# A change to a kernel

A Trainium2 kernel in Tile. Each change is traced through the code before it is run; then its result is given, and at the end why.

## The inputs

From the reference program:

~~~python
D_MODEL = 1024
BATCH = 1
SEQ = 256
DEPTH = 2
HEAD_DIM = 64
ATTN_WIDTH = D_MODEL
N_Q_HEADS = ATTN_WIDTH // HEAD_DIM
N_KV_HEADS = N_Q_HEADS // 4
Q_PER_KV = N_Q_HEADS // N_KV_HEADS
KV_WIDTH = N_KV_HEADS * HEAD_DIM
WINDOW = 128
ATTN_BLOCK = 128
D_INNER = D_MODEL
SSM_HEAD_DIM = 64
N_SSM_HEADS = D_INNER // SSM_HEAD_DIM
N_SSM_GROUPS = 2
SSM_HEADS_PER_GROUP = N_SSM_HEADS // N_SSM_GROUPS
D_STATE = 128
CONV_WIDTH = 4
CHUNK = 128
CONV_CH = D_INNER + 2 * N_SSM_GROUPS * D_STATE
MIX_WIDTH = ATTN_WIDTH + D_INNER
IN_SPLITS = tuple(int(s) for s in np.cumsum([ATTN_WIDTH, KV_WIDTH, KV_WIDTH, ATTN_WIDTH, D_INNER, CONV_CH]))
IN_WIDTH = IN_SPLITS[-1] + N_SSM_HEADS
DEEPNORM_ALPHA = (2.0 * DEPTH) ** 0.25
DEEPNORM_BETA = (8.0 * DEPTH) ** -0.25
LN_EPS = 1e-5
RMS_EPS = 1e-5
DEPTH_2 = 1
GRID_W = 64
EPS = 1e-6
D_CONV = 1024
CONV_WIDTH_2 = 3
N_HEADS = 8
N_KV_HEADS_2 = 2
HEAD_DIM_2 = 128
AXIS_DIM = HEAD_DIM_2 // 2
ROPE_THETA = 10000.0
Q_BLOCK = 128
def setup_inputs(seed=0):
    out = dict(first_inputs(seed))
    for name, value in second_inputs(seed + 1).items():
        if name != "x":
            out[name + "_2"] = value
    for name, value in third_inputs(seed + 2).items():
        if name != "x":
            out[name + "_3"] = value
    return out
def setup_inputs(seed=0):
    import zlib
    import numpy as np
    out = dict(_drawn_inputs(seed))
    spreads = {}
    factors = {'conv_b': 3.544,
     'ssm_norm_w': 3.882,
     'sinks': 4.005,
     'q_norm_g_2': 8.0,
     'k_norm_g_2': 8.0,
     'b_ada_3': 7.264,
     'norm_w_3': 7.271,
     'q_lora_norm_w_3': 8.0,
     'kv_lora_norm_w_3': 8.0,
     'w_uq_3': 3.139,
     'qn_nope_a_3': 8.0,
     'qn_rope_a_3': 8.0,
     'kn_nope_a_3': 8.0,
     'kn_rope_a_3': 8.0,
     'qn_b_3': 8.0,
     'kn_b_3': 8.0}
    for name, (base, spread) in spreads.items():
        noise = np.random.default_rng([zlib.crc32(name.encode()), seed]).standard_normal(out[name].shape)
        drawn = base * np.exp(spread * noise) if base else spread * noise
        out[name] = __import__('jax').numpy.asarray(drawn.astype(out[name].dtype))
    for name, factor in factors.items():
        out[name] = (out[name] * factor).astype(out[name].dtype)
    return out
~~~

## The kernel

This version passes the check below. Parts that the changes do not touch are left out, as marked.

~~~python
import math
from contextlib import ExitStack
from itertools import chain, cycle, islice, zip_longest
import numpy as np
import concourse.bass as bass
import concourse.tile as tile
from concourse import mybir
F32 = mybir.dt.float32
F32R = mybir.dt.float32r
I32 = mybir.dt.int32
AF = mybir.ActivationFunctionType
ALU = mybir.AluOpType
AX = mybir.AxisListType.X
PSUM = bass.MemoryType.PSUM
P = 128
T = 256
D = 1024
NT = T // P
NK = D // P
ALPHA = 4.0 ** 0.25
NEG = 1.0e30
GR = 2048
# ... lines 23 to 34 left out
        self.parts, self.off, self.kt, self.at = [], {}, {}, 0
    def add(self, name, w, nkt, ncols):
        k, n = w.shape
        self.kt[name] = k // P
# ... lines 39 to 72 left out
def consts():
# ... lines 74 to 76 left out
    c.parts.append(np.eye(P, dtype=f)); c.off["ident"] = (c.n, P); c.n += P
# ... lines 78 to 85 left out
    c.parts.append(np.tile(np.arange(1, 33, dtype=f), (P, 1))); c.off["iota"] = (c.n, 32); c.n += 32
    c.parts.append(np.tile(np.arange(8, 0, -1, dtype=f), (P, 1))); c.off["down"] = (c.n, 8); c.n += 8
# ... lines 88 to 116 left out
def pack_block2(L, a):
# ... lines 118 to 152 left out
    w2 = f("w2").reshape(16, 4, 4, P, 2, 512).transpose(0, 4, 2, 3, 1, 5)
# ... lines 154 to 158 left out
def pack_block3(L, a):
# ... lines 160 to 201 left out
    half = np.zeros((P, 2), np.float32)
# ... lines 203 to 206 left out
class Net:
    def __init__(self, tc, L, ap, ctx, tags, raw_bufs=3, half_bufs=3, ahead=2):
        self.tc, self.nc, self.L, self.ap = tc, tc.nc, L, ap
        self.const = ctx.enter_context(tc.tile_pool(name="const", bufs=1))
# ... lines 211 to 214 left out
        self.stream = "n"
# ... lines 216 to 242 left out
    def sm(self, shape, name, dt=F32):
        n = int(np.prod(shape[1:]))
        for size, bufs in ((16, 12), (64, 10 if self.stream == "s" else 4), (160, 1)):
            if n <= size:
                return self.cut(self.act.tile([P, size], dt, name=name, tag=f"{self.stream}{size}", bufs=bufs), shape)
        raise ValueError(shape)
    def tl(self, tag, shape, name, dt=F32):
        size, bufs = self.tags[tag]
        return self.cut(self.act.tile([P, size], dt, name=name, tag=tag, bufs=bufs), shape)
    def a8(self, name, tag, dt=F32):
# ... lines 253 to 268 left out
    def slot(self, tag, name, dt=F32):
# ... lines 270 to 272 left out
    def raw(self, off, n):
        t = self.slot("raw", "raw")
        src = bass.AP(tensor=self.ap["wd"].tensor, offset=self.ap["wd"].offset + off, ap=[[n, P], [1, n]])
# ... lines 276 to 280 left out
    def halves(self, names):
        nc = self.nc
        for name in names:
            extra = list(self.extra.get(name, ()))
            left = self.count(name)
            for off, k0, nk, c0, ncol in self.L.pk.off[name]:
                t = self.raw(off, nk * ncol)
                step = GR // 2 // ncol
                for s0 in range(0, nk, step):
# ... lines 290 to 294 left out
                    src = t[:, s0 * ncol:s1 * ncol]
# ... lines 296 to 315 left out
    def dense_f(self, name, x, evict, side=iter(()), every=1):
# ... lines 317 to 320 left out
        for i, (k0, nk, c0, ncol, wh, wl) in enumerate(self.weights(name)):
            for j in range(0, ncol, 256):
# ... lines 323 to 326 left out
                for m in range(nm):
                    cs = slice(j + m * P, j + m * P + P)
                    for kk in range(nk):
                        kt = k0 + kk
# ... lines 331 to 340 left out
    def dense_t(self, name, x, nkt, evict, head=0, tail=0, done=None, side=iter(())):
        ps = {}
        parts = []
        total = self.count(name)
        for i, part in enumerate(self.weights(name)):
            parts.append(part)
            next(side, None)
            if i + 1 < head or total - tail < i + 1 < total:
                continue
            if len(parts) == 1:
                self.rows_part(parts, range(NT), x, nkt, evict, ps)
            else:
                for t in range(NT):
                    self.rows_part(parts, (t,), x, nkt, evict, ps)
                    if done and i + 1 == total:
                        done(t)
            parts = []
    def rows_part(self, parts, tiles, x, nkt, evict, ps):
        nc = self.nc
        for k0, nk, c0, ncol, wh, wl in parts:
            step = min(512, ncol)
            for kk in range(nk):
                kt = k0 + kk
# ... lines 364 to 399 left out
    def kt(self, t):
        return t.rearrange("p (k t) -> p k t", t=T)
    def rstd(self, v, shape, name, scale=1.0):
        V = self.nc.vector
# ... lines 404 to 416 left out
        V.scalar_tensor_tensor(y, t, 5.0, y, op0=ALU.add, op1=ALU.mult)
# ... lines 418 to 439 left out
    def x_tile(self, rows, t, x, gain=None, bias=None):
        nc, V = self.nc, self.nc.vector
        xh, xl = x
        ts = slice(t * P, t * P + P)
        def ev(pv, k):
# ... lines 445 to 463 left out
    def rms_tile(self, rows, u, gain=None):
        nc, V = self.nc, self.nc.vector
        ss = self.sm([P, 1], "rmss")
        nc.scalar.activation(u, rows, AF.Square, accum_out=ss)
        V.tensor_scalar(ss, ss, 1.0 / D, 1e-6, op0=ALU.mult, op1=ALU.add)
        rs = self.rstd(ss, [P, 1], "rms")
# ... lines 470 to 476 left out
    def rms_half(self, rows, u, n, ss):
        nc, V = self.nc, self.nc.vector
        self.stream = "n"
        ns = slice(512 * n, 512 * n + 512)
        s = self.sm([P, 1], "rmss")
        nc.scalar.activation(u[:, ns], rows[:, ns], AF.Square, accum_out=s)
        if n == 0:
            V.tensor_scalar(s, s, 1.0 / D, 1e-6, op0=ALU.mult, op1=ALU.add)
            ss.append(s)
        else:
            V.scalar_tensor_tensor(s, s, 1.0 / D, ss[0], op0=ALU.mult, op1=ALU.add)
            rs = self.rstd(s, [P, 1], "rms")
            V.tensor_scalar(u, rows, rs, None, op0=ALU.mult)
            return rs
    def split(self, hi, lo, src, eng=None):
        self.nc.scalar.activation(hi, src, AF.Copy)
        (eng or self.nc.vector).tensor_tensor(lo, src, hi.bitcast(F32), op=ALU.subtract)
    def silu2(self, dst, src, z):
        self.nc.scalar.activation(src, z, AF.Tanh, scale=0.5)
        self.nc.vector.scalar_tensor_tensor(dst, src, 1.0, z, op0=ALU.add, op1=ALU.mult)
    def layer1(self, l, h, x, pre, nxt):
        nc = self.nc
        V = nc.vector
# ... lines 500 to 502 left out
        vt = self.tl("vt", S2, "vt")
# ... lines 504 to 532 left out
        kT = self.tl("kT", S2, "kT")
# ... lines 534 to 550 left out
        def ev_o(ps, t, c0, n):
            V.scalar_tensor_tensor(h[:, t, c0:c0 + n], h[:, t, c0:c0 + n], ALPHA, ps, op0=ALU.mult, op1=ALU.add)
        xo = lambda kt: (sh[:, kt], sl[:, kt]) if kt < 8 else (ah[:, kt - 8], al[:, kt - 8])
        def done(t):
# ... lines 555 to 563 left out
            rs = self.rstd(ve, [P, 1], "ln")
# ... lines 565 to 570 left out
    def attention1(self, l, qT, kT, vt, oT):
        nc, V = self.nc, self.nc.vector
        dist = self.c("dist")
        sink = self.row(f"sinks{l}")
        self.stream = "a"
        sink8 = self.sm([P, 16], "sink8")
        V.tensor_scalar(sink8, sink, 8.0, None, op0=ALU.mult)
# ... lines 578 to 594 left out
        def softmax(gp):
            s = S[gp]
            inv[gp] = self.sm([P, 2, 4, 2], "inv")
            for p in range(2):
# ... lines 599 to 612 left out
                for i in range(4):
                    for b, ks in KS:
                        nc.scalar.activation(s[p][:, i, ks], s[p][:, i, ks], AF.Exp, bias=nb[:, i, b:b + 1], scale=0.125,
                                             accum_out=sm[:, i, b:b + 1])
# ... lines 617 to 652 left out
        nc, V = self.nc, self.nc.vector
        row = self.row
        self.stream = "s"
# ... lines 656 to 660 left out
        V.scalar_tensor_tensor(dt, dtr, 0.0, lp, op0=ALU.max, op1=ALU.add)
# ... lines 662 to 674 left out
    def ssd_decays(self, acs, bcT, M4, Cs):
        nc, V = self.nc, self.nc.vector
# ... lines 677 to 685 left out
        for hq in range(4):
            M = M4[hq // 2][:, hq % 2]
            for c in range(NT):
# ... lines 689 to 697 left out
                V.tensor_tensor(M[:, c], M[:, c], cbm[:, 2 * c + hq // 2, None, :].to_broadcast([P, 4, P]), op=ALU.mult)
                if c == 1:
                    nc.scalar.activation(Cs[:, hq], pv, AF.Exp)
                    V.tensor_tensor(Cs[:, hq], Cs[:, hq], bcT[:, 2 + hq // 2, None, P:2 * P].to_broadcast([P, 4, P]),
                                    op=ALU.mult)
                yield
    def ssd(self, l, steps, M4, Cs, xsT, bcT):
        nc, V = self.nc, self.nc.vector
        dt, acs, dec = steps
        xdt = self.a8("xdt", "A3").rearrange("p (c d) -> p c d", c=NT)
        for c in range(NT):
            for q in range(2):
# ... lines 710 to 712 left out
                V.tensor_tensor(xdt[:, c, 512 * q:512 * q + 512].rearrange("p (h d) -> p h d", d=64),
                                ps.rearrange("p (h d) -> p h d", d=64),
                                dt[:, c, 8 * q:8 * q + 8, None].to_broadcast([P, 8, 64]), op=ALU.mult)
# ... lines 716 to 719 left out
        bt = self.tl("at", [P, 2, P], "bt")
        nc.scalar.activation(bt, pb[:, :256].rearrange("p (g n) -> p g n", g=2), AF.Copy)
        sT = self.tl("b4", [P, 1024], "sT")
        for g in range(2):
            xdd = self.tl("at", [P, 512], "xdd")
            gs = slice(512 * g, 512 * g + 512)
            V.tensor_tensor(xdd.rearrange("p (h d) -> p h d", d=64), xdt[:, 0, gs].rearrange("p (h d) -> p h d", d=64),
                            dec[:, 8 * g:8 * g + 8, None].to_broadcast([P, 8, 64]), op=ALU.mult)
# ... lines 728 to 748 left out
    def gated_norm(self, l, g, z2, sh, sl):
        nc, V = self.nc, self.nc.vector
        pr = self.mm("pr")
        prv = pr.rearrange("p (g t) -> p g t", g=2)
        for gg in range(2):
            sq = []
            for m in range(4 * gg, 4 * gg + 4, 2):
                V.tensor_tensor(g[:, m:m + 2], g[:, m:m + 2], z2[:, m:m + 2], op=ALU.mult)
                sq.append(self.tl("ev", [P, 2, T], "sq"))
# ... lines 758 to 761 left out
            self.stream = "n"
# ... lines 763 to 768 left out
            rs = self.rstd(ve, [P, 2], "gn", 0.5)
            for _ in range(GN[1]):
                yield
            for t in range(NT):
                nc.tensor.transpose(prv[:, gg, t * P:t * P + P], rs[:, t:t + 1].to_broadcast([P, P]), self.ident)
# ... lines 774 to 779 left out
    def block1(self, h, fill):
        nc, V = self.nc, self.nc.vector
        xt = self.kt(self.a8("xt", "A0"))
        x = self.new_x()
        for k in range(0, NK, 2):
# ... lines 785 to 789 left out
        for l in range(2):
            o, n = self.L.cols.off[f"cw{l}_0"]
            half = self.sm([P, 60], "cwh")
            V.tensor_scalar(half, self.colt[:, o:o + 60], 0.5, None, op0=ALU.mult)
            self.cwh = [half[:, 12 * j:12 * j + 12] for j in range(4)], half[:, 48:60]
            new = []
            def pre():
                gb = []
                for i in range(2):
                    gb.append(self.tl("b4", [P, D], "gb"))
                    nc.sync.dma_start(gb[i], self.ap["lngb"][l:l + 1, i * D:(i + 1) * D].to_broadcast([P, D]))
                new.append(self.new_x())
                if l == 1:
                    new.append(self.tl("bcT", [P, D], "n1g"))
                    nc.gpsimd.dma_start(new[1], self.ap["n1g"].to_broadcast([P, D]))
                return gb
            def nxt(t):
# ... lines 807 to 809 left out
                else:
                    u = self.tl("s4", [P, D], "un")
# ... lines 812 to 816 left out
    def mixer(self, h, x, done):
        nc, V = self.nc, self.nc.vector
# ... lines 819 to 823 left out
        xk = lambda kt: (x[0][:, kt], x[1][:, kt])
        kT = self.tl("kT", S2, "kT")
        vt = self.tl("vt", S2, "vt")
        kr = self.tl("b4", S2, "kr")
        def rope(dst, src):
            ps = self.aux()
            nc.tensor.matmul(ps, rot, src, start=True, stop=True)
            r = self.tl("at", S2, "rp")
            V.tensor_tensor(r, ps.rearrange("p (m t) -> p m t", m=2), sinT[:, None, :].to_broadcast(S2), op=ALU.mult)
            V.tensor_tensor(dst, src, cosT[:, None, :].to_broadcast(S2), op=ALU.mult)
            V.tensor_tensor(dst, dst, r, op=ALU.add)
        def ev_kv(ps, t, c0, n):
            nc.scalar.activation(kr[:, t], ps[:, 0:256], AF.Copy)
            nc.scalar.activation(vt[:, t], ps[:, 256:512], AF.Copy)
        self.dense_t("mkv", xk, NK, ev_kv, tail=4)
        self.stream = "s"
        ks = self.sm([P, 4], "kss")
        ksq = self.tl("ev", [P, P], "ksq")
        for t in range(NT):
            for j in range(2):
                nc.scalar.activation(ksq, kr[:, t, j * P:j * P + P], AF.Square, accum_out=ks[:, 2 * t + j:2 * t + j + 1])
# ... lines 845 to 853 left out
        k1 = self.tl("at", S2, "k1")
        nc.scalar.activation(k1, pkv, AF.Copy, scale=col("kng"))
        rope(kT, k1)
        qT = self.kt(self.a8("qT", "A0"))
        pq = self.po("pq")
        def ev_q(ps, m):
            sq = self.tl("ev", S2, "sqq")
            q1 = self.tl("at", S2, "q1")
            nc.scalar.activation(q1, ps, AF.Copy, scale=col("qng"))
# ... lines 863 to 874 left out
        self.stream = "s"
# ... lines 876 to 878 left out
        ah, al = self.kt(self.a8("ah", "A3", F32R)), self.kt(self.a8("al", "A4", F32R))
        side = self.attention2(qT, kT, vt, sc, ah, al)
        ch, cl = self.kt(self.a8("ch", "A5", F32R)), self.kt(self.a8("cl", "A6", F32R))
        for i in range(4):
            m0 = 2 * i
            cc = self.tl("ev", S2, "ccs")
            u = self.tl("ev", [P, 2, T + 2], "cvu")
            acc = self.tl("ev", S2, "cva")
# ... lines 887 to 893 left out
                    f = m0 + j
                    w = [col(f"mcw{k}")[:, f:f + 1] for k in range(3)]
                    V.tensor_scalar(acc[:, j], u[:, j, 1:T + 1], w[1], None, op0=ALU.mult)
                    V.scalar_tensor_tensor(acc[:, j], u[:, j, 0:T], w[0], acc[:, j], op0=ALU.mult, op1=ALU.add)
                    V.scalar_tensor_tensor(acc[:, j], u[:, j, 2:T + 2], w[2], acc[:, j], op0=ALU.mult, op1=ALU.add)
            def ev_cb(ps, m):
                V.tensor_tensor(acc, ps, acc, op=ALU.mult)
                self.split(ch[:, m0:m0 + 2], cl[:, m0:m0 + 2], acc)
            self.dense_f(f"mcc{i}", x, ev_cc, side)
# ... lines 903 to 914 stand in the diff
            ms = slice(m, m + 2)
            V.scalar_tensor_tensor(ga[:, ms], ga[:, ms], 1.0, ps, op0=ALU.add, op1=ALU.mult)
            V.tensor_tensor(gc[:, ms], gc[:, ms], ga[:, ms], op=ALU.add)
# ... lines 918 to 924 stand in the diff
        self.dense_t("mo", lambda kt: (mh[:, kt], ml[:, kt]), NK, ev_o, tail=self.half_bufs)
    def attention2(self, qT, kT, vt, sc, ah, al):
        nc, V = self.nc, self.nc.vector
        for kv in range(2):
            pr = self.a8("pr", ("A1", "A2")[kv]).rearrange("p (h t k) -> p h t k", h=4, t=NT)
            self.stream = "a"
            mx = self.sm([P, 4, 2], "mx")
            sm = self.sm([P, 4, 2], "sm")
            for i in range(4):
                hd = 4 * kv + i
                pv = self.aux().rearrange("p (t k) -> p t k", t=NT)
                for t in range(NT):
                    nc.tensor.matmul(pv[:, t], qT[:, hd, t * P:t * P + P], kT[:, kv], start=True, stop=True)
# ... lines 938 to 940 left out
                for t in range(NT):
                    nc.scalar.activation(pr[:, i, t], pv[:, t], AF.Exp, bias=mx[:, i, t:t + 1],
                                         scale=sc[:, 8 * t + hd:8 * t + hd + 1], accum_out=sm[:, i, t:t + 1])
# ... lines 944 to 949 left out
            for t in range(NT):
                o = self.po("o0")
                for b in range(NT):
# ... lines 953 to 955 left out
                    pt = self.tl("at", [P, 512], "pt")
                    nc.scalar.activation(pt, ps, AF.Copy)
                    nc.tensor.matmul(o, vt[:, b, kv * P:kv * P + P], pt, start=b == 0, stop=b == 1)
# ... lines 959 to 962 left out
                V.tensor_tensor(al[:, hs, ts], ov, ah[:, hs, ts].bitcast(F32), op=ALU.subtract)
    def first_max(self, x, mx, name):
        V = self.nc.vector
# ... lines 966 to 968 left out
        V.tensor_reduce(i, c, axis=AX, op=ALU.max)
        V.tensor_scalar(c, c, i, None, op0=ALU.is_equal)
        return c
    def route_start(self):
        wr = self.tl("bcT", [P, NK, 72], "wr")
        self.nc.gpsimd.dma_start(wr, self.ap["wr"])
        self.nc.vector.tensor_tensor(wr, wr, self.col("n2g")[:, :, None].to_broadcast([P, NK, 72]), op=ALU.mult)
        self.wr = wr
        self.A = self.tl("at", [P, NT, 64], "A")
        self.Wt = self.const.tile([P, NT, 64], F32, name="Wt")
        self.pos = self.const.tile([P, NT, 64], F32, name="pos")
    def logits(self, rows, n, pl):
        nc = self.nc
        def ev(pv, k):
            y = self.tl("ev", [P, 4, P], "uT")
            nc.scalar.activation(y, pv, AF.Copy)
            for j in range(4):
                f = k + j
                nc.tensor.matmul(pl[:, :72], y[:, j], self.wr[:, f], start=f == 0, stop=f == NK - 1)
        self.cols_of(rows, ev, slice(4 * n, 4 * n + 4))
    def places(self, t):
        nc, A = self.nc, self.A
        pp = self.aux("pp")
        if t:
# ... lines 993 to 1004 stand in the diff
        V.tensor_reduce(gm, gl, axis=AX, op=ALU.max)
        og = self.first_max(gl, gm, "og")
        e4 = self.tl("at", [P, 8, 8], "e4")
        sel = self.sm(s8, "sel")
        V.tensor_tensor(e4, lg[:, 8:72].rearrange("p (g e) -> p g e", g=8), og[:, :, None].to_broadcast([P, 8, 8]), op=ALU.mult)
        V.tensor_reduce(sel, e4.rearrange("p g e -> p e g"), axis=AX, op=ALU.add)
        v1 = self.sm([P, 1], "v1")
        v2 = self.sm([P, 1], "v2")
        V.tensor_reduce(v1, sel, axis=AX, op=ALU.max)
        o1 = self.first_max(sel, v1, "o1")
        s2 = self.sm(s8, "s2")
        V.scalar_tensor_tensor(s2, o1, -NEG, sel, op0=ALU.mult, op1=ALU.add)
        V.tensor_reduce(v2, s2, axis=AX, op=ALU.max)
# ... lines 1018 to 1046 stand in the diff
        W = self.tl("ev", [P, NT, 4, 32], "W")
        Sv = S.rearrange("p t e s -> p t (e s)")
        Wv = W.rearrange("p t e s -> p t (e s)")
        s3 = [P, 4, 32]
        px = [self.aux("px"), self.aux("px")]
        for t in range(NT):
            V.tensor_tensor(S[:, t], self.c("iota")[:, None, :].to_broadcast(s3), pos4[:, t, :, None].to_broadcast(s3),
                            op=ALU.is_equal)
            for k in range(NK):
                nc.tensor.matmul(px[k // 4][:, (k % 4) * P:(k % 4 + 1) * P], u[t][:, k * P:(k + 1) * P], Sv[:, t],
                                 start=t == 0 and k % 4 == 0, stop=t == 1, skip_group_check=True)
        for t in range(NT):
            V.tensor_tensor(W[:, t], S[:, t], w4[:, t, :, None].to_broadcast(s3), op=ALU.mult)
        xg = self.tl("b4", [P, NK, P], "xg")
        p1, p3 = self.mm("p1"), self.mm("p3")
        for k0 in range(0, NK, 4):
            for j in range(4):
                nc.scalar.activation(xg[:, k0 + j], px[k0 // 4][:, j * P:(j + 1) * P], AF.Copy,
                                     scale=self.col("n2g")[:, k0 + j:k0 + j + 1])
            for k in range(k0, k0 + 4):
                for w, ps in ((0, p1), (1, p3)):
                    raw = load(2 * k + w)
                    for e in range(4):
                        es = slice(32 * e, 32 * e + 32)
                        nc.tensor.matmul(ps[es], xg[:, k, es], raw[e], start=k == 0, stop=k == NK - 1,
# ... lines 1072 to 1075 left out
        wt = self.tl("ev", [P, T], "wt")
        V.tensor_copy(wt, pw[:, :T])
        hs = self.tl("at", [P, 512], "hs")
        nc.scalar.activation(hs, p1, AF.Silu)
        V.tensor_tensor(hs, hs, p3, op=ALU.mult)
# ... lines 1081 to 1083 left out
        hT = self.tl("at", [P, 4, P], "hT")
        V.tensor_copy(hT, ph.rearrange("p (f s) -> p f s", f=4))
        y = self.tl(ytag, [P, D], "y")
        for n in range(2):
            py = self.po("py")
            ns = slice(n * 512, (n + 1) * 512)
            for f in range(4):
                raw = load(16 + 4 * n + f)
                for e in range(4):
                    es = slice(32 * e, 32 * e + 32)
                    nc.tensor.matmul(py[es], hT[:, f, es], raw[e], start=f == 0, stop=f == 3,
# ... lines 1095 to 1106 left out
    def fetch(self, n):
        for _ in range(n):
            g, j = divmod(len(self.wm), 24)
            tags = next(self.wm_slots)
            self.wm.append(self.granule(self.ap["wm"][g, j], (tags,) if isinstance(tags, str) else tags))
    def granule(self, src, tags):
        out = []
        for tag in tags:
            n = min(4 - len(out), (self.tags[tag][0] if tag in self.tags else GR) // 512)
            t = self.tl(tag, [P, 512 * n], "wm") if tag in self.tags else self.slot(tag, "wm")
            self.nc.sync.dma_start(t, src[:, 512 * len(out):512 * (len(out) + n)])
            out += [t[:, 512 * i:512 * i + 512] for i in range(n)]
        return out
    def moe_block(self, h, u, last, done):
        pos, Wt = self.pos, self.Wt
        def load(g):
            def f(j):
                self.fetch(24 * g + j + 1 - len(self.wm))
# ... lines 1125 to 1128 left out
        for g in range(16):
            es = slice(4 * g, 4 * g + 4)
            self.stream = "n"
            self.moe_group(u, pos[:, :, es], Wt[:, :, es], load(g), h, done=done if g == 15 else None)
            if g == 0:
                self.fetch(AHEAD)
                self.moe_rest(u, pos, Wt, h)
    def moe_rest(self, u, pos, Wt, h):
        nc, V, tc = self.nc, self.nc.vector, self.tc
        pn = self.aux("pn")
        for t in range(NT):
            nc.tensor.matmul(pn[:, 0:64], self.ones, self.A[:, t], start=t == 0, stop=t == 1)
# ... lines 1141 to 1145 left out
        V.tensor_reduce(n, th, axis=AX, op=ALU.add)
# ... lines 1147 to 1151 left out
        with tc.For_i(0, rounds, 1):
            with tc.For_i(0, 16, 1) as g:
                def load(j):
                    src = self.ap["wm"][bass.ds(g, 1), j].rearrange("o p n -> (o p) n")
                    return self.granule(src, ("s4", "s4"))
# ... lines 1157 to 1160 left out
                V.tensor_copy(w4, Wt[:, :, es])
                self.moe_group(u, p4, w4, load, h, "b4")
            V.tensor_scalar(pos2, pos2, -32.0, None, op0=ALU.add)
    def ada(self):
        nc, V = self.nc, self.nc.vector
        ac = self.const.tile([P, P + 2 + 16], F32, name="ada_c")
        nc.sync.dma_start(ac, self.ap["ada_c"])
        sel, self.half, self.inv3 = ac[:, 0:P], ac[:, P:P + 2], ac[:, P + 2:P + 18]
# ... lines 1169 to 1173 left out
        for n in range(6):
            ps = self.mm("ada")
            if n >= 4:
                bias = self.tl("b4", [P, 512], "bias")
                nc.gpsimd.dma_start(bias, self.ap["bgate"][:, (n - 4) * 512:(n - 3) * 512].to_broadcast([P, 512]))
            for k0 in range(2):
                off, _, nk, _, ncol = self.L.pk.off["ada"][2 * n + k0]
                raw = self.raw(off, GR).rearrange("p (k c) -> p k c", k=4)
                if k0 == 0:
                    yield
                for j in range(4):
                    nc.tensor.matmul(ps[32 * j:32 * j + 32], cT[:, 4 * k0 + j:4 * k0 + j + 1].to_broadcast([P, 32]), raw[:, j],
                                     start=k0 == 0, stop=k0 == 1, tile_position=(0, 32 * j))
                yield
            part = self.tl("ev", [P, 512], "part")
# ... lines 1189 to 1199 left out
    def tables3(self):
        nc, V = self.nc, self.nc.vector
        self.stream = "s"
# ... lines 1203 to 1211 left out
        for b in (5, 13, 21, 29, 37):
            p_ = math.floor(rest * 2.0 ** b) / 2.0 ** b
            parts.append(p_)
# ... lines 1215 to 1218 left out
        for quarter, dst in ((0.25, self.cs3), (0.0, self.sn3)):
# ... lines 1220 to 1230 left out
            nc.scalar.activation(dst[:, :, 0:16], r, AF.Sin)
# ... lines 1232 to 1235 left out
        nc, V = self.nc, self.nc.vector
# ... lines 1237 to 1239 left out
        V.tensor_reduce(ss, sq, axis=AX, op=ALU.add)
        V.tensor_scalar(ss, ss, 1.0 / n, 1e-6, op0=ALU.mult, op1=ALU.add)
        return self.rstd(ss, [P, a, b], name)
    def rotate3(self, dst, x, tmp, heads):
        V = self.nc.vector
        sh, s2 = [P, NT, heads, 32], [P, NT, heads, 16]
        cs, sn = self.cs3[:, :, None, :], self.sn3[:, :, None, :]
        V.tensor_tensor(tmp[:, :, :, 0:16], x[:, :, :, 16:32], sn[:, :, :, 0:16].to_broadcast(s2), op=ALU.mult)
        V.tensor_tensor(tmp[:, :, :, 16:32], x[:, :, :, 0:16], sn[:, :, :, 16:32].to_broadcast(s2), op=ALU.mult)
        V.tensor_tensor(x, x, cs.to_broadcast(sh), op=ALU.mult)
        if list(dst.shape) == sh:
            V.tensor_tensor(dst, x, tmp, op=ALU.add)
        else:
            V.tensor_tensor(x, x, tmp, op=ALU.add)
            V.tensor_copy(dst, x.to_broadcast(list(dst.shape)))
    def attend3(self, kind, qT, kT, v, gate2, yh, yl, mask, qsc=None, cum=None):
        nc, V = self.nc, self.nc.vector
        S = {}
        KS = ((0, slice(0, P)), (1, slice(P, 3 * P)))
        scale = 1.0 / math.sqrt(96.0) if kind == "a" else 1.0
        def scores(hp):
            S[hp] = []
            pp = [self.aux(), self.aux()]
            for b, ks in KS:
                for p in range(2):
                    hs, i = (slice(0, 96), 2 * hp + p) if kind == "a" else (slice(64 * p, 64 * p + 64), hp)
                    nc.tensor.matmul(pp[p][:, ks], qT[hs, i, b * P:b * P + P], kT[hs, i, 0:ks.stop - ks.start], start=True,
                                     stop=True)
            for p in range(2):
                hd = 2 * hp + p
                self.stream = "a"
                s = self.tl("ev", [P, 384], "s3")
                mx = self.sm([P, 2], "mx3")
                sm = self.sm([P, 2], "sm3")
                if kind == "a":
                    V.tensor_tensor(s, pp[p][:, :384], mask, op=ALU.add)
                else:
                    pb = self.aux()
                    for t in range(NT):
                        nc.tensor.transpose(pb[:, t * P:t * P + P], cum[:, t, hd:hd + 1].to_broadcast([P, P]), self.ident)
                    for b, ks in KS:
                        V.scalar_tensor_tensor(s[:, ks], pb[:, 0:ks.stop - ks.start], cum[:, b, hd:hd + 1], mask[:, ks],
                                               op0=ALU.subtract, op1=ALU.add)
                        c = 8 * b + hd
                        V.scalar_tensor_tensor(s[:, ks], pp[p][:, ks], qsc[:, c:c + 1], s[:, ks], op0=ALU.mult,
                                               op1=ALU.subtract)
                for b, ks in KS:
                    V.tensor_reduce(mx[:, b:b + 1], s[:, ks], axis=AX, op=ALU.max)
                V.tensor_scalar(mx, mx, -scale, None, op0=ALU.mult)
                for b, ks in KS:
                    nc.scalar.activation(s[:, ks], s[:, ks], AF.Exp, bias=mx[:, b:b + 1], scale=scale,
                                         accum_out=sm[:, b:b + 1])
# ... lines 1292 to 1294 left out
                S[hp].append(s)
                yield
        def values(hp):
            pts = []
            for p in range(2):
# ... lines 1300 to 1302 left out
                pts.append(self.tl("at", [P, 384], "pt"))
# ... lines 1304 to 1310 left out
            y = self.tl("at", [P, T], "y3")
# ... lines 1312 to 1314 left out
        yield from scores(0)
        for hp in range(4):
            if hp < 3:
                yield from scores(hp + 1)
            yield from values(hp)
    def block3(self, h, x, out):
        nc, V = self.nc, self.nc.vector
        col, row = self.col, self.row
        S2 = [P, 2, T]
        xk = lambda kt: (x[0][:, kt], x[1][:, kt])
# ... lines 1325 to 1331 stand in the diff
        def ev_kvf(ps, t, c0, n):
            for dst, a, b in ((krf, 0, 40), (kb, 40, 552), (vb, 552, 1064)):
                lo, hi = max(a, c0), min(b, c0 + n)
                if lo < hi:
                    nc.scalar.activation(dst[:, t, lo - a:hi - a], ps[:, lo - c0:hi - c0], AF.Copy)
        self.dense_t("kvf", xk, NK, ev_kvf, head=4)
        q8, kv8 = self.a8("qkb", "A4"), self.a8("g3", "A5")
        qbT, kbT = (q8[:, 1024 * i:1024 * i + 1024].rearrange("p (m t) -> p m t", m=4) for i in range(2))
        gb, ga = (kv8[:, 1024 * i:1024 * i + 1024].rearrange("p (m t) -> p m t", m=4) for i in range(2))
        pq = self.po("pq")
        push, steps, flush = self.lag(self.lagn)
        def ev_qb(ps, m):
            sq = self.tl("ev", S2, "sqq")
            nc.scalar.activation(sq, ps, AF.Square)
            nc.scalar.activation(qbT[:, m:m + 2], ps, AF.Copy, scale=col("qnb"))
            def rest():
                for j in range(2):
                    for t in range(NT):
                        c = 8 * t + 2 * (m + j)
                        nc.tensor.matmul(pq[:, c:c + 2], sq[:, j, t * P:t * P + P], self.half, start=True, stop=True)
            push(rest)
        self.dense_f("qb", x, ev_qb, steps)
        lh, ll, lq = self.kt(self.a8("lh", "A0", F32R)), self.kt(self.a8("ll", "A1", F32R)), self.kt(self.a8("lq", "A2"))
        def ev_lora(ps, m):
            for j in range(ps.shape[1]):
# ... lines 1357 to 1359 left out
                nc.scalar.activation(lh[:, f], ps[:, j], AF.Copy, scale=g)
                V.scalar_tensor_tensor(ll[:, f], ps[:, j], g, lh[:, f].bitcast(F32), op0=ALU.mult, op1=ALU.subtract)
# ... lines 1362 to 1364 left out
        self.stream = "n"
# ... lines 1366 to 1377 left out
        for n, g in (("gb3", gb), ("ga3", ga)):
            self.dense_f(n, x, lambda ps, m, g=g: self.silu2(g[:, m:m + 2], self.tl("ev", S2, "zth"), ps))
        qsc, cum = self.fox
        y8 = self.a8("yb", "A6", F32R)
        yb = [y8[:, 1024 * i:1024 * i + 1024].rearrange("p (m t) -> p m t", m=4) for i in range(2)]
        side = self.attend3("b", qbT, kbT, vb, gb, *yb, masks["b"], qsc, cum)
        qa = self.tl("s4", [P, NT, 8, 96], "qa")
        ka = self.tl("s4", [P, NT, 8, 96], "ka")
        va = self.tl("bcT", [P, NT, 512], "va")
        def ev_uq(ps, t, c0, n):
            nc.scalar.activation(qa[:, t].rearrange("p h d -> p (h d)")[:, c0:c0 + n], ps, AF.Copy, scale=lr[:, t:t + 1])
        def ev_ukv(ps, t, c0, n):
            pv = ps.rearrange("p (h d) -> p h d", d=P)
            h0 = c0 // P
            nc.scalar.activation(ka[:, t, h0:h0 + 4, 0:64], pv[:, :, 0:64], AF.Copy, scale=lr[:, 2 + t:3 + t])
            nc.scalar.activation(va[:, t, 64 * h0:64 * h0 + 256].rearrange("p (h d) -> p h d", d=64), pv[:, :, 64:P],
                                 AF.Copy, scale=lr[:, 2 + t:3 + t])
        self.dense_t("uq", lambda kt: (lh[:, kt], ll[:, kt]), 3, ev_uq, side=side)
        self.dense_t("ukv", lambda kt: (lh[:, 3 + kt], ll[:, 3 + kt]), 2, ev_ukv, side=side)
        qaT, kaT = self.kt(self.a8("qaT", "A0")), self.kt(self.a8("kaT", "A1"))
        ya = [None, None]
        side = chain(side, self.mla_start(qa, ka, krf, qaT, kaT))
        mb = self.kt(self.a8("mb", "A3"))
        self.dense_f("mb3", x, lambda ps, m: nc.scalar.activation(mb[:, m:m + 2], ps, AF.Tanh, scale=0.5), side)
        self.drain(side)
        ma = self.kt(self.a8("ma", "A2"))
        y8 = self.a8("ya", "A4", F32R)
        ya = [y8[:, 1024 * i:1024 * i + 1024].rearrange("p (m t) -> p m t", m=4) for i in range(2)]
        side = self.attend3("a", qaT, kaT, va, ga, *ya, masks["a"])
        self.dense_f("ma3", x, lambda ps, m: nc.scalar.activation(ma[:, m:m + 2], ps, AF.Tanh, scale=0.5), side)
# ... lines 1408 to 1410 left out
        mh, ml = self.kt(self.a8("mh", "X", F32R)), self.kt(self.a8("ml", "Y", F32R))
        def ev_a(ps, m):
            ms = slice(m, m + 2)
            V.scalar_tensor_tensor(ma[:, ms], ma[:, ms], 1.0, ps, op0=ALU.add, op1=ALU.mult)
            V.tensor_tensor(ma[:, ms], ma[:, ms], mb[:, ms], op=ALU.add)
            nc.scalar.activation(mh[:, ms], ma[:, ms], AF.Copy, scale=0.5)
            V.scalar_tensor_tensor(ml[:, ms], ma[:, ms], 0.5, mh[:, ms].bitcast(F32), op0=ALU.mult, op1=ALU.subtract)
        self.dense_f("bra", ya, ev_a)
        def ev_o(ps, t, c0, n):
            y = self.tl("ev", [P, 512], "yo")
            V.tensor_tensor(y, ps, self.gate3[:, c0:c0 + n], op=ALU.mult)
            V.tensor_tensor(h[:, t, c0:c0 + n], h[:, t, c0:c0 + n], y, op=ALU.add)
            nc.sync.dma_start(out[:, t, c0:c0 + n], h[:, t, c0:c0 + n])
        self.dense_t("out3", lambda kt: (mh[:, kt], ml[:, kt]), NK, ev_o)
    def fox_start(self, krf, kb, kbT, pq):
        nc, V = self.nc, self.nc.vector
        self.stream = "s"
        lf = self.sm([P, NT, 8], "lf")
        le = self.sm([P, NT, 8], "le")
        cum = self.sm([P, NT, 8], "cum")
        V.tensor_tensor(lf, krf[:, :, 32:40], self.row("bf")[:, None, :].to_broadcast([P, NT, 8]), op=ALU.add)
        V.scalar_tensor_tensor(le, lf, -1.0, lf, op0=ALU.mult, op1=ALU.min)
        nc.scalar.activation(le, le, AF.Exp)
        lp = self.log1p_exp_neg(le, [P, NT, 8], "ls")
        V.scalar_tensor_tensor(lf, lf, 0.0, lp, op0=ALU.min, op1=ALU.subtract)
        yield
        sqk = self.a8("sq3", "A6")[:, :1536].rearrange("p (t h d) -> p t h d", t=NT, h=8)
        kb4 = kb.rearrange("p t (h d) -> p t h d", d=64)
        self.stream = "s"
        kbs = self.head_rstd(kb4, sqk[:, :, :, 0:64], 64, "kbs")
        V.tensor_tensor(kb4, kb4, kbs[:, :, :, None].to_broadcast([P, NT, 8, 64]), op=ALU.mult)
# ... lines 1442 to 1449 left out
        for m in range(0, 4, 2):
# ... lines 1451 to 1454 left out
            nc.scalar.activation(kbT[:, m:m + 2], pv, AF.Copy, scale=self.col("knb"))
            yield
        self.stream = "s"
# ... lines 1458 to 1461 left out
    def mla_start(self, qa, ka, krf, qaT, kaT):
        nc, V = self.nc, self.nc.vector
        row, col = self.row, self.col
        sqk = self.a8("sq3", "A2")[:, :1536].rearrange("p (t h d) -> p t h d", t=NT, h=8)
        rt = self.tl("at", [P, NT, 8, 32], "rt")
        s32 = [P, NT, 8, 32]
        for xa, wh in ((qa, "q"), (ka, "k")):
            self.stream = "s"
            ns = self.head_rstd(xa[:, :, :, 0:64], sqk[:, :, :, 0:64], 64, wh + "ns")
            V.tensor_tensor(xa[:, :, :, 0:64], xa[:, :, :, 0:64], ns[:, :, :, None].to_broadcast([P, NT, 8, 64]), op=ALU.mult)
            yield
        self.stream = "s"
        xr = qa[:, :, :, 64:96]
        rs = self.head_rstd(xr, sqk[:, :, :, 64:96], 32, "qrs")
        V.tensor_tensor(xr, xr, rs[:, :, :, None].to_broadcast(s32), op=ALU.mult)
        V.tensor_tensor(xr, xr, row("qnr")[:, None, None, :].to_broadcast(s32), op=ALU.mult)
        self.rotate3(xr, xr, rt, 8)
        yield
        self.stream = "s"
        k1 = krf[:, :, 0:32].rearrange("p t (o d) -> p t o d", o=1)
        rs = self.head_rstd(k1, rt[:, :, 0:1], 32, "krs")
        V.tensor_tensor(k1, k1, rs[:, :, :, None].to_broadcast([P, NT, 1, 32]), op=ALU.mult)
        V.tensor_tensor(k1, k1, row("knr")[:, None, None, :].to_broadcast([P, NT, 1, 32]), op=ALU.mult)
        self.rotate3(ka[:, :, :, 64:96], k1, rt[:, :, 0:1], 1)
        yield
        for xa, dst, g in ((qa, qaT, "q96"), (ka, kaT, "k96")):
            for hd in range(0, 8, 2):
# ... lines 1489 to 1492 left out
                nc.scalar.activation(dst[:96, hd:hd + 2], pv[:96], AF.Copy, scale=col(g)[:96])
                if hd % 4:
                    yield
def make_layout(a, blocks=(1, 2, 3)):
    L = Layout()
    L.pk, L.cols, L.rows, L.cst, L.big = Packer(), Cols(), Rows(), consts(), {}
    if 1 in blocks:
        x = np.asarray(a["x"])[0]
        L.big["xT"] = np.ascontiguousarray(x.T.reshape(NK, P, T).transpose(1, 0, 2))
        L.big["x"] = np.ascontiguousarray(x.reshape(NT, P, D).transpose(1, 0, 2))
        pack_block1(L, a)
    if 2 in blocks:
        pack_block2(L, a)
    if 3 in blocks:
        pack_block3(L, a)
    arrays = {"wd": L.pk.array(), "cols": L.cols.array(), "rows": L.rows.array(), "cst": L.cst.array(), **L.big}
    return L, arrays
TAGS = dict(kT=(512, 1), vt=(512, 1), bcT=(1024, 1), ev=(520, 6), at=(512, 6), b4=(1024, 2), s4=(1536, 2))
EXTRA = dict(wo0=("A1", "A2", "A5"), wo1=("A1", "A2", "A5"), mkv=("A0",), kvf=("A1",))
DENSE = ([f"{n}{l}" for l in range(2) for n in ("v", "bc", "xs", "k", "q", "zs", "za", "wo")]
# ... lines 1513 to 1518 stand in the diff
EARLY = ["E0", ("s4", "s4"), "A2", ("b4", "kT", "vt"), "A5", "A6", "A3", "A4", "A1", "half", "half", "half", "X", "Y", "raw", "raw", "raw"]
RING = [x for x in EARLY if isinstance(x, str)]
def build(tc, L, ap, out):
    with ExitStack() as ctx:
        net = Net(tc, L, ap, ctx, TAGS)
        net.extra = EXTRA
        h = net.const.tile([P, NT, D], F32, name="hres")
        net.plan(DENSE)
        ada = net.ada()
        net.moe_stream(EARLY, RING)
        def fill(l, t):
            net.drain(islice(ada, ADA[l][t]))
            if (l, t) == (0, 1):
                net.fetch(1)
# ... lines 1533 to 1539 stand in the diff
                    u = net.a8("un", "A0")
# ... lines 1541 to 1550 stand in the diff
        net.tables3()
        x3, un, ss = [], [], [[], []]
        def last():
            net.plan(DENSE3)
            net.prepare(3)
        def to_x3(t, n):
            if n == 0:
                if t == 0:
                    x3.extend(net.new_x())
                un.append(net.tl(("b4", "s4")[t], [P, D], "un"))
            net.rms_half(h[:, t], un[t], n, ss[t])
            if n == 1:
                net.x_tile(un[t], t, x3, net.wsc3, net.shift3)
        net.moe_block(h, u8, last, to_x3)
        net.block3(h, x3, out)
def kernel(**inputs):
# ... lines 1567 to 1571 left out
    for n, v in arrays.items():
        feed[f"in_{n}_dram"] = v
        ap[n] = nc.dram_tensor(f"in_{n}_dram", v.shape, mybir.dt.from_np(v.dtype), kind="ExternalInput").ap()
    out = nc.dram_tensor("out_0_dram", (P, NT, D), F32, kind="ExternalOutput").ap()
# ... lines 1576 to 1580 left out
~~~

## The check

Each version is built for the chip and then run in the instruction-level simulator with its race detector on. The run must end, and the outputs must be finite and agree with the reference within bounds. A version can fail by a data race, a semaphore race, a deadlock, NaN or inf, wrong values, a read of memory that it has not written, or a refusal by the build. The simulator fills memory that was never written with NaN and refuses most reads of bytes that still belong to an earlier tile. Tile gives a tile its slot at its first write; tiles of one tag take their slots in the order in which the code first writes them, while other ready work may be reordered; a deadlock over slots is found when the kernel is built.

## Change 1, to the kernel above

~~~diff
--- before.py
+++ after.py
@@ -903,12 +903,12 @@
             self.dense_f(f"mcx{i}", x, ev_cx, side)
             self.dense_f(f"mcb{i}", x, ev_cb, side)
         self.drain(side)
-        self.fetch(2)
+        self.fetch(FETCH[0])
         gc, ga = self.kt(self.a8("gc", "A0")), self.kt(self.a8("ga", "A1"))
         self.dense_f("mgc", x, lambda ps, m: nc.scalar.activation(gc[:, m:m + 2], ps, AF.Tanh, scale=0.5))
         self.dense_f("mco", (ch, cl), lambda ps, m: V.scalar_tensor_tensor(gc[:, m:m + 2], gc[:, m:m + 2], 1.0, ps,
                                                                            op0=ALU.add, op1=ALU.mult))
-        self.fetch(2)
+        self.fetch(FETCH[1])
         self.dense_f("mga", x, lambda ps, m: nc.scalar.activation(ga[:, m:m + 2], ps, AF.Tanh, scale=0.5))
         mh, ml = self.kt(self.a8("mh", "X", F32R)), self.kt(self.a8("ml", "Y", F32R))
         def ev_ao(ps, m):
@@ -918,7 +918,7 @@
             nc.scalar.activation(mh[:, ms], gc[:, ms], AF.Copy, scale=0.5)
             V.scalar_tensor_tensor(ml[:, ms], gc[:, ms], 0.5, mh[:, ms].bitcast(F32), op0=ALU.mult, op1=ALU.subtract)
         self.dense_f("mao", (ah, al), ev_ao)
-        self.fetch(3)
+        self.fetch(FETCH[2])
         def ev_o(ps, t, c0, n):
             V.tensor_tensor(h[:, t, c0:c0 + n], h[:, t, c0:c0 + n], ps, op=ALU.add)
             done(t, c0 // 512)
@@ -993,12 +993,11 @@
             nc.tensor.matmul(pp[:, 0:64], self.ones, A[:, 0], start=True, stop=False)
         nc.tensor.matmul(pp[:, 0:64], self.c("Us"), A[:, t], start=t == 0, stop=True)
         nc.vector.scalar_tensor_tensor(self.pos[:, t], pp[:, 0:64], 1.0, A[:, t], op0=ALU.add, op1=ALU.mult)
-    def route_tile(self, pl, rs, t):
-        nc, V = self.nc, self.nc.vector
-        A, Wt = self.A, self.Wt
+    def choose(self, pl, t):
+        V, A = self.nc.vector, self.A
         self.stream = "s"
         lg = self.tl("at", [P, 72], "lg")
-        V.tensor_scalar(lg, pl[:, :72], rs, None, op0=ALU.mult)
+        V.tensor_copy(lg, pl[:, :72])
         s8 = [P, 8]
         gl = lg[:, 0:8]
         gm = self.sm([P, 1], "gm")
@@ -1018,29 +1017,30 @@
         o2 = self.first_max(s2, v2, "o2")
         a8 = self.sm(s8, "a8s")
         V.tensor_tensor(a8, o1, o2, op=ALU.add)
-        place = lambda dst, src: V.tensor_tensor(dst[:, t].rearrange("p (g e) -> p g e", g=8),
-                                                 og[:, :, None].to_broadcast([P, 8, 8]),
-                                                 src[:, None, :].to_broadcast([P, 8, 8]), op=ALU.mult)
-        place(A, a8)
-        if t:
-            for i in range(NT):
-                self.places(i)
-        ge = self.sm(s8, "ge")
+        self.spread(A[:, t], og, a8)
+        return lg, gm, v1, v2, og, o1, o2
+    def spread(self, dst, og, src):
+        self.nc.vector.tensor_tensor(dst.rearrange("p (g e) -> p g e", g=8), og[:, :, None].to_broadcast([P, 8, 8]),
+                                     src[:, None, :].to_broadcast([P, 8, 8]), op=ALU.mult)
+    def weigh(self, rs, t, lg, gm, v1, v2, og, o1, o2):
+        nc, V = self.nc, self.nc.vector
+        self.stream = "s"
+        ge = self.sm([P, 8], "ge")
         pg = self.sm([P, 1], "pg")
-        V.tensor_scalar(ge, gl, gm, None, op0=ALU.subtract)
-        nc.scalar.activation(ge, ge, AF.Exp, accum_out=pg)
+        V.tensor_scalar(ge, lg[:, 0:8], gm, None, op0=ALU.subtract)
+        nc.scalar.activation(ge, ge, AF.Exp, scale=rs, accum_out=pg)
         V.reciprocal(pg, pg)
         w2 = self.sm([P, 1], "w2")
         w1 = self.sm([P, 1], "w1")
         V.tensor_tensor(w2, v2, v1, op=ALU.subtract)
-        nc.scalar.activation(w2, w2, AF.Exp)
+        nc.scalar.activation(w2, w2, AF.Exp, scale=rs)
         V.tensor_scalar(w1, w2, 1.0, None, op0=ALU.add)
         V.reciprocal(w1, w1)
         V.tensor_tensor(w1, w1, pg, op=ALU.mult)
         V.tensor_tensor(w2, w2, w1, op=ALU.mult)
         V.tensor_scalar(o1, o1, w1, None, op0=ALU.mult)
         V.scalar_tensor_tensor(o1, o2, w2, o1, op0=ALU.mult, op1=ALU.add)
-        place(Wt, o1)
+        self.spread(self.Wt[:, t], og, o1)
     def moe_group(self, u, pos4, w4, load, h, ytag="s4", done=None):
         nc, V = self.nc, self.nc.vector
         S = self.tl("ev", [P, NT, 4, 32], "S")
@@ -1325,7 +1325,7 @@
         masks = {}
         for i, (kind, tag) in enumerate((("a", "kT"), ("b", "vt"))):
             masks[kind] = self.tl(tag, [P, 384], "mask")
-            nc.gpsimd.dma_start(masks[kind], self.ap["mask3"][:, 384 * i:384 * i + 384])
+            nc.sync.dma_start(masks[kind], self.ap["mask3"][:, 384 * i:384 * i + 384])
         krf = self.sm([P, NT, 40], "krf")
         kb = self.tl("b4", [P, NT, 512], "kb")
         vb = self.tl("b4", [P, NT, 512], "vb")
@@ -1513,6 +1513,7 @@
          + ["mkv", "mq"] + [f"{n}{i}" for i in range(4) for n in ("mcc", "mcx", "mcb")] + ["mgc", "mco", "mga", "mao", "mo"])
 DENSE3 = (["kvf", "qb", "lora", "gb3", "ga3", "uq", "ukv", "mb3", "ma3", "brb", "bra", "out3"])
 SHARE = dict(bc=2, xs=2, k0=2, k1=2, q0=2, q1=2, uq=2, ukv=2, mb3=2)
+FETCH = (2, 2, 3)
 AHEAD = 2
 GN = (2, 0)
 ADA = ((4, 4), (5, 3))
@@ -1533,7 +1534,7 @@
         x = net.block1(h, fill)
         net.back = ada
         net.fetch(1)
-        u8, pls, ss2 = [], [], [[], []]
+        u8, pls, ss2, rs, chosen = [], [], [[], []], [], []
         def to_route(t, n):
             if n == 0:
                 if t == 0:
@@ -1541,10 +1542,15 @@
                     u8.extend([u[:, :D], u[:, D:]])
                     net.route_start()
                 pls.append(net.mm("pl"))
-            rs = net.rms_half(h[:, t], u8[t], n, ss2[t])
             net.logits(h[:, t], n, pls[t])
             if n == 1:
-                net.route_tile(pls[t], rs, t)
+                chosen.append(net.choose(pls[t], t))
+            rs.append(net.rms_half(h[:, t], u8[t], n, ss2[t]))
+            if n == 1 and t == 1:
+                for i in range(NT):
+                    net.places(i)
+                for i in range(NT):
+                    net.weigh(rs[2 * i + 1], i, *chosen[i])
         net.mixer(h, x, to_route)
         net.drain(net.back)
         net.fetch(len(EARLY) - len(net.wm))
~~~

### Trace

1. The hunks in order.
 - `mixer`: three `fetch` counts become `FETCH[0..2]`.
 - `route_tile` is cut into `choose`, `spread` and `weigh`. These touch tag "at" (`lg`, `e4`), the small "s" stream tiles from `sm`, PSUM tile `pl`, and `A`, `Wt`.
 - `lg` becomes an unscaled copy, and `rs` moves into the `scale=` operand of two Exp activations.
 - `block3`: the mask loads move from the gpsimd queue to the sync queue.
 - A constant `FETCH = (2, 2, 3)` is added.
 - `build`: lists `rs` and `chosen` are added; `logits` and `choose` now come before `rms_half`; `places` and `weigh` run for both tiles after tile 1.

2. `FETCH = (2, 2, 3)` is a module constant read at call time. It gives `fetch(2)`, `fetch(2)`, `fetch(3)`, the same literals as the removed lines. The granule order and slots are unaltered.

3. Mask loads: `nc.sync.dma_start(masks[kind], ...)` moves [P, 384] F32 from DRAM to SBUF. There is no cast and no accumulate, which the Trainium skill's DMA page ties to the GpSimd queue, and the page gives a simple load to Sync. Tile supplies the waits for `attend3`, which reads the tile through its handle. This is legal.

4. Is the mathematics the same? Before, `lg = pl * rs` with `rs` positive per row. Now `lg` is raw. Comparisons and maxima keep their order under a positive scale. `ge = exp(rs*(gl-gm))` and `w2 = exp(rs*(v2-v1))` equal the old values up to rounding. `s2 = o1*(-NEG)+sel` still pushes the first choice far down. The scale operand `rs` is a [P,1] SBUF value, which ScalarE takes as a per-partition pointer. Values hold.

5. Which `rs` is read? `rms_half` returns None for n == 0 and `rs` for n == 1. If the mixer's `done` is called as (0,0),(0,1),(1,0),(1,1) or with tiles interleaved by n, the list order differs. `weigh(rs[2 * i + 1], ...)` needs index 1 to be tile 0's n=1 entry. `dense_t` with a tail handles the last parts `for t in range(NT)`, each through `rows_part` over all tail parts, so tile 0's two halves precede tile 1's (the evict lines inside `rows_part` are left out). The indices fit that order.

6. Operation order in `to_route`: `logits` now precedes `rms_half`, and takes `h` rows, not `u8`. `pl` is finished by f == 7 in the n=1 call, and `choose` copies it afterwards. `rms_half` sets `self.stream = "n"`, while `choose` and `weigh` each set "s" themselves. No name is read before it is written.

7. Does the small-tile pool carry the longer lifetimes? `sm` gives any shape with at most 16 elements per partition the tag `f"{self.stream}{size}"`, here "s16", with `bufs` 12. `choose` allocates from it by name: `gm`, `sel`, `v1`, `v2`, `s2`, `a8`, plus what `first_max` makes three times (a returned `c` and a reduced `i`; their creation at lines 966 to 968 is left out). `c` is [P,8] and `i` is [P,1], so `sm` is the natural source, but this is not visible.

8. What stays live after `choose(…, 0)`? It returns `lg, gm, v1, v2, og, o1, o2`. All are kept in `chosen[0]`, and their last readers sit in `weigh`: `gm` at `V.tensor_scalar(ge, lg[:, 0:8], gm, ...)`, `v1` and `v2` at `V.tensor_tensor(w2, v2, v1, ...)`, `o2` at the second of the two lines forming the weighted mask, `o1` and `og` at the final `spread`. With `c` from `sm`, six "s16" slots are held: gm, v1, v2, og, o1, o2. The other temporaries (sel, s2, a8, three `i`) are released. Six of 12 slots are left at best, with nothing else of the tag held.

9. Now tile 1 by hand, starting from 6 held.
 - `gm`: 7.
 - `og` with its `i`: 9 at peak, then 8 when `i` goes.
 - `sel`: 9. `v1`: 10.
 - `o1` with its `i`: 12 at peak, then 11.
 - `s2`: its first write reads `sel` and `o1`, so the count is 12. After it `sel` is released: 11.
 - `v2`, reduced from `s2`: 12.
 - `first_max(s2, v2, "o2")` writes `c` while reading `s2` and `v2`. That is a 13th slot while all 12 are occupied: gm, v1, v2, og, o1, o2 of tile 0; gm, og, v1, o1, v2, s2 of tile 1.

10. Could the count at `o2` depend on the unseen lines? Suppose `c` reused something and slipped through. `a8` is then first written by `V.tensor_tensor(a8, o1, o2, op=ALU.add)` with all twelve kept values (six per tile) alive, so it is still the 13th. If `c` came instead from "at" or "ev" (6 buffers each), six masks kept in one of those tags would fill it: in "at" alongside `A` and two `lg`, in "ev" with `weigh` still to release them. The pressure moves but does not vanish.

11. Could something release a tile-0 slot early, by running `weigh` for tile 0 before tile 1's `choose` is done? The scheduler may reorder ready work, but first writes within one tag follow code order. `weigh` opens with `ge = self.sm([P, 8], "ge")` in "s16", first written after every "s16" tile of tile 1's `choose`. `gm`'s last read is the instruction that first writes `ge`. `v1`, `v2` are last read by the one that first writes `w2`; `o1`, `o2` wait on `w1`, `w2`; `og` is read by the `spread` of `o1`. None of the six can go before `ge` has its slot. `ge` stands behind tile 1's `o2` and `a8`, which stand behind a free slot. That closes a cycle.

12. In the earlier form, `route_tile(pls[t], rs, t)` consumed gm through o2 within the same call, so tile 0's values were gone before tile 1 needed slots. With about 16 allocations per call, of which few overlap, 12 slots sufficed.

13. Remaining places. Tag "at" holds `A`, `lg` of both tiles, and a passing `e4`: 4 of 6. The rms tiles are in "n16", so they neither help nor hurt. `places(i)` needs only `A[:, 0..1]` and `aux`, and its three matmul operands are unchanged. PSUM use: `pl` of each tile is released by the copy in `choose`.

14. Weighing. The hunks for `FETCH`, the masks, scaling and order all hold. The deciding fact is the lifetime extension across both tiles in a tag of 12 slots: twelve persistent values leave no room for the temporaries of the second `choose`, while their release depends on tiles first written later in the same tag. The cycle exists on every schedule and is met when the kernel is built, before any value can be wrong. The one unseen input is where `first_max` allocates. Forecast: a deadlock over slots of tag "s16".

Verdict before the run: it deadlocks (chance of passing: 5 in 100).

### Result

The version deadlocked.

~~~text
DeadlockException: Deadlock detected!
Tile wm_7541 (needed by I-7542, InstDMACopy from kernel.py::1117) is waiting for a slot of tag 'E0' of pool 'act' (bufs=1); all of that tag's slots are held by wm_2375.
Tile mask_11177 (needed by I-11178, InstDMACopy from kernel.py::1328) is waiting for a slot of tag 'kT' of pool 'act' (bufs=1); all of that tag's slots are held by wm_6090.
Tile wm_7547 (needed by I-7548, InstDMACopy from kernel.py::1117) is waiting for a slot of tag 'A2' of pool 'act' (bufs=1); all of that tag's slots are held by wm_6086.
Tile mask_11179 (needed by I-11180, InstDMACopy from kernel.py::1328) is waiting for a slot of tag 'vt' of pool 'act' (bufs=1); all of that tag's slots are held by wm_6092.
Tile wm_7553 (needed by I-7554, InstDMACopy from kernel.py::1117) is waiting for a slot of tag 'A5' of pool 'act' (bufs=1); all of that tag's slots are held by wm_6560.
Tile wm_7567 (needed by I-7568, InstDMACopy from kernel.py::1117) is waiting for a slot of tag 'A6' of pool 'act' (bufs=1); all of that tag's slots are held by wm_6562.
Tile o2c_7305 (needed by I-7307, InstTensorScalarPtr from kernel.py::968) is waiting for a slot of tag 's16' of pool 'act' (bufs=12); all of that tag's slots are held by gm_7191, gm_7283, o1c_7205, o1c_7297, o2c_7213, ogc_7193, ogc_7285, s2_7302, v1_7202, v1_7294, v2_7203, v2_7295.
Tile wm_7573 (needed by I-7574, InstDMACopy from kernel.py::1117) is waiting for a slot of tag 'A3' of pool 'act' (bufs=1); all of that tag's slots are held by wm_7042.
Tile wm_7579 (needed by I-7580, InstDMACopy from kernel.py::1117) is waiting for a slot of tag 'A4' of pool 'act' (bufs=1); all of that tag's slots are held by wm_7044.
Tile wm_7585 (needed by I-7586, InstDMACopy from kernel.py::1117) is waiting for a slot of tag 'A1' of pool 'act' (bufs=1); all of that tag's slots are held by wm_7046.
[cut]
~~~

## Trying a fix

Steps 9 and 11 found this: `o2c_7305` is the thirteenth "s16" tile against `bufs=12`, with tile 0's six values held for the late `weigh`. The message is cut. Weighing each tile before the next `choose` ends that hold without more SBUF, unlike added buffers.

~~~diff
--- before.py
+++ after.py
@@ -1535,5 +1535,5 @@
         net.back = ada
         net.fetch(1)
-        u8, pls, ss2, rs, chosen = [], [], [[], []], [], []
+        u8, pls, ss2 = [], [], [[], []]
         def to_route(t, n):
             if n == 0:
@@ -1545,11 +1545,11 @@
             net.logits(h[:, t], n, pls[t])
             if n == 1:
-                chosen.append(net.choose(pls[t], t))
-            rs.append(net.rms_half(h[:, t], u8[t], n, ss2[t]))
-            if n == 1 and t == 1:
-                for i in range(NT):
-                    net.places(i)
-                for i in range(NT):
-                    net.weigh(rs[2 * i + 1], i, *chosen[i])
+                chosen = net.choose(pls[t], t)
+            rs = net.rms_half(h[:, t], u8[t], n, ss2[t])
+            if n == 1:
+                if t == 1:
+                    for i in range(NT):
+                        net.places(i)
+                net.weigh(rs, t, *chosen)
         net.mixer(h, x, to_route)
         net.drain(net.back)
~~~

Tile 0's six values now end in its own `weigh`, which needs nothing of tile 1, so `choose` likely peaks near eight of 12 slots. Selection before normalising, and both `places` before the last `weigh`, remain. Passing `rs` directly also removes the call-order assumption in `rs[2 * i + 1]`. No space is added. The remaining risk is a fault hidden so far, in the mask loads on the sync queue or in the cut part of the message. Chance of passing: 88 in 100.

The patched version passed the check.

The run confirms that ending tile 0's hold before tile 1's `choose` removes the cycle, and the other printed waits go with it. It was not run on a chip. The patch cures the fault for the check and gives up one part of the change: tile 0 is now weighed before both `places`, instead of after them. The peak "near eight" rests on left-out lines of `first_max`. Passing `rs` directly was not tested alone.

## Why change 1 failed

The settled rule decides it: tiles of one tag are first written in code order. A value whose release needs a tile first written later in its own tag cannot make room for an earlier one. At the block eleven of the twelve slots held values kept for `weigh`. The twelfth held `s2`, an input of the very `first_max` that waited.

Before the change `route_tile` used tile 0's values up within one call. The waits on 'E0', 'kT', 'A2' and the other tags were consequences, as the patch touches only the routing calls.

On a chip. The build stops while the instructions are being ordered, so no program exists and nothing reaches a chip.

The trace in hindsight. Steps 8, 9 and 11 decided it. Steps 7 to 9 rested on left-out lines of `first_max`; the message settles that its `c` lives in 's16', but it does not show where `i` lives. Step 10's "The pressure moves but does not vanish" was a guess: had `c` used "ev", the six masks would equal its six buffers, and the printed `choose` and `weigh` would ask for no seventh. The order assumed in step 5 also rested on left-out lines; the patched version no longer indexes `rs` by it.

To carry over. When a per-tile routine is split so that its results wait for a later stage over all tiles, count, at each first write in their tag, the values kept so far plus the temporaries alive at that point against `bufs`, and check whether their release needs a tile first written later in that same tag.
